# A change to a kernel

A Trainium2 kernel in raw Bass. Each change is traced through the code before it is run; then its result is given, and at the end why.

## The inputs

From the reference program:

~~~python
D_MODEL = 1024
BATCH = 1
SEQ = 512
DEPTH = 1
POOL_WINDOWS = (2, 4, 8, 16)
N_POOL_GROUPS = len(POOL_WINDOWS)
POOL_WIDTH = D_MODEL
POOL_GROUP = POOL_WIDTH // N_POOL_GROUPS
HEAD_DIM = 64
N_Q_HEADS = D_MODEL // HEAD_DIM
N_KV_HEADS = 2
GQA_GROUP = N_Q_HEADS // N_KV_HEADS
WINDOW = 128
BLOCK = 128
ROPE_DIM = HEAD_DIM // 4
ROPE_THETA = 500000.0
Q_WIDTH = N_Q_HEADS * HEAD_DIM
KV_WIDTH = N_KV_HEADS * HEAD_DIM
D_FF = 2816
CONV_WIDTH = 3
EPS = 1e-6
IN_WIDTH = POOL_WIDTH + Q_WIDTH + 2 * KV_WIDTH + 2 * D_MODEL
N_META = 16
GRID_W = 64
DN_HEADS = 4
DN_HEAD_DIM = 128
DN_WIDTH = DN_HEADS * DN_HEAD_DIM
DN_CHUNK = 64
CONV_W = 5
AT_Q_HEADS = 8
AT_KV_HEADS = 2
AT_HEAD_DIM = 64
AT_WIDTH = AT_Q_HEADS * AT_HEAD_DIM
AT_KV_WIDTH = AT_KV_HEADS * AT_HEAD_DIM
Q_BLOCK = 128
ROPE_THETA_2 = 10000.0
ROPE_AXIS_DIM = AT_HEAD_DIM // 2
D_FF_2 = 4 * D_MODEL
MIX_WIDTH = DN_WIDTH + AT_WIDTH
IN_COLS = 4 * DN_WIDTH + 4 * DN_HEADS + AT_WIDTH + 2 * AT_KV_WIDTH
def setup_inputs(seed=0):
    out = dict(first_inputs(seed))
    for name, value in second_inputs(seed + 1).items():
        if name != "x":
            out[name + "_2"] = value
    return out
def setup_inputs(seed=0):
    import zlib
    import numpy as np
    out = dict(_drawn_inputs(seed))
    spreads = {}
    factors = {'q_norm': 8.0,
     'k_norm': 8.0,
     'sinks': 53.69,
     'conv_b': 3.098,
     'dn_out_norm_2': 11.736,
     'q_norm_2': 24.29,
     'k_norm_2': 24.654,
     'norm_mix_pre_2': 2.869,
     'norm_mix_post_2': 4.116,
     'norm_mlp_pre_2': 15.132,
     'norm_mlp_post_2': 57.929}
    for name, (base, spread) in spreads.items():
        noise = np.random.default_rng([zlib.crc32(name.encode()), seed]).standard_normal(out[name].shape)
        drawn = base * np.exp(spread * noise) if base else spread * noise
        out[name] = __import__('jax').numpy.asarray(drawn.astype(out[name].dtype))
    for name, factor in factors.items():
        out[name] = (out[name] * factor).astype(out[name].dtype)
    return out
~~~

## The kernel

This version passes the check below. Parts that the changes do not touch are left out, as marked.

~~~python
from contextlib import ExitStack
import concourse.bass as bass
import numpy as np
from concourse import mybir
P = 128
F32 = mybir.dt.float32
F32R = mybir.dt.float32r
I32 = mybir.dt.int32
ALU = mybir.AluOpType
ACT = mybir.ActivationFunctionType
AX = mybir.AxisListType.X
T = 512
META = 16
L = META + T
HALF = L // 2
D = 1024
KT = D // P
# ... lines 18 to 20 left out
FF2 = 4 * D
FT2 = FF2 // P
NB = T // P
NLEV = 6
# ... lines 25 to 48 left out
_C = [("ident", P), ("blk64", P), ("rot2", P), ("swap", P), ("upto_f", P), ("upto_b", P),
      ("lev_f", (NLEV + 1) * P), ("lev_b", (NLEV + 1) * P),
      ("rows_f", NLEV + 1), ("rows_b", NLEV + 1)]
# ... lines 52 to 58 left out
def constants():
# ... lines 60 to 77 left out
    for n in range(NLEV + 1):
        b = 1 << n
        row, col = i[:, None] // b, i[None, :] // b
        lev.append(((row % 2 == 1) & (col == row - 1)).astype(np.float32))
    put("lev_f", np.concatenate([m.T for m in lev], 1))
    put("lev_b", np.concatenate(lev, 1))
    put("rows_f", np.stack([-((i >> n) % 2 == 0).astype(np.float32) for n in range(NLEV + 1)], 1))
    put("rows_b", np.stack([-((i >> n) % 2 == 1).astype(np.float32) for n in range(NLEV + 1)], 1))
    c1 = np.zeros((P, NC1), np.float32)
    for m in range(P):
        if m % 64 < 8:
            c1[m + 8, m] = -1.0
        elif m % 64 < 16:
            c1[m - 8, m] = 1.0
    k = np.arange(256)
    ok = (k[None, :] <= i[:, None] + P) & (i[:, None] + P - k[None, :] < P)
    c1[:, P:P + 256] = np.where(ok, 0.0, -1e30)
    for g, w in enumerate((2, 4, 8, 16)):
        c1[:, P + 256 + 16 * g:P + 272 + 16 * g] = np.minimum(np.arange(16) + 1, w)
    inv = np.float32(500000.0) ** (-np.arange(0, 16, 2, dtype=np.float32) / np.float32(16))
    c1[:, NC1 - 1] = np.where(i % 64 < 16, inv[i % 8], 0.0)
    t = np.arange(T)
    freqs = np.float32(10000.0) ** (-np.arange(16, dtype=np.float32) / np.float32(16))
    ang = np.zeros((P, L), np.float32)
    for m in range(P):
        x = (t // 64 if m % 64 < 32 else t % 64).astype(np.float32)
        ang[m, META:] = x * freqs[m % 16]
    return c, c1, np.concatenate([np.cos(ang), np.sin(ang)], 1).astype(np.float32)
def wait(eng, sem, value):
    if isinstance(value, int) and value <= 0:
        return
    eng.wait_ge(sem, value)
PE_M = ["A", "T", "P1", "XY1", "P2", "XY2", "P3", "XY3", "KV", "VN", "OS"]
DVE_M = ["D", "E", "X", "XY1", "XY2", "XY3", "KV", "O"]
# ... lines 112 to 124 stand in the diff
                f"XY{_n}": 25.5 + 9.5 * (_n - 1), f"XY{_n}v": 28.5 + 9.5 * (_n - 1)})
def in_order(meta, real, engine=""):
    work = [(100 * (st + d / 2) + DUE.get(name + engine, DUE.get(name)), st, d, name)
            for st in range(NB) for d in range(2) for name in real]
    return [(-1, d, name) for name in meta for d in range(2)] + [w[1:] for w in sorted(work, key=lambda w: w[0])]
class Steps:
    def __init__(self, eng, sem, base=0):
        self.eng, self.sem, self.base, self.n = eng, sem, base, 0
    def __call__(self, ins):
        ins.then_inc(self.sem, 1)
        self.n += 1
    def settle(self):
        self.eng.wait_ge(self.sem, self.base + self.n)
def build(nc, w_stream, w_ba, x_t, vec, cst, cst1, cst2, pos, out):
    ctx = ExitStack()
    with ctx:
        def sb(name, shape, dt=F32):
            return ctx.enter_context(nc.sbuf_tensor(name, shape, dt))
        def sem(name):
            return ctx.enter_context(nc.semaphore(name))
        ps = ctx.enter_context(nc.psum_tensor("ps", [P, 8, 512], F32))
        raw = [sb(f"raw{i}", [P, 8, P]) for i in range(2)]
        w_hi = [sb(f"w_hi{i}", [P, 8, P], F32R) for i in range(4)]
        w_lo = [sb(f"w_lo{i}", [P, 8, P], F32R) for i in range(4)]
        xT = sb("xT", [P, KT, L])
        h_hi = sb("h_hi", [P, KT, L], F32R)
# ... lines 151 to 157 left out
        arena = sb("arena", [P, AC])
# ... lines 159 to 212 left out
        DQ, DK, DV = ar(4, L), ar(4, L), ar(4, L)
# ... lines 214 to 216 left out
        G, BETA, BH, NBE, KD, EGL, GCC = (ar(5, 8) for _ in range(7))
# ... lines 218 to 230 left out
        lane = [{n: ar(4, P) for n in ("EM", "QE", "QD", "AT", "X", "Y", "P")} for _ in range(2)]
        ST = [ar(4, P) for _ in range(2)]
        head_sq = [lane[0][n].rearrange("p a b -> p (a b)") for n in ("EM", "X", "Y", "P")]
# ... lines 234 to 253 left out
        S = {n: sem(n) for n in names}
        dn_pe = [sem(f"dn_pe{i}") for i in range(2)]
        dn_v = [sem(f"dn_v{i}") for i in range(2)]
        dn_a = [sem(f"dn_a{i}") for i in range(2)]
        dn_p = [sem(f"dn_p{i}") for i in range(2)]
# ... lines 259 to 272 left out
        REAL = slice(META, L)
# ... lines 274 to 276 left out
        def _(sp):
            sp.dma_start(xT[:, 0:4, :], x_t[:, 0:4, :]).then_inc(S["x_loaded0"], 16)
            def load(i):
                for j in range(4):
                    if j >= 2:
                        sp.wait_ge(split_done[j - 2], i + 1)
                    elif not isinstance(i, int) or i > 0:
# ... lines 284 to 294 left out
                    sp.dma_start(rot1, cst1[:, 0:P]).then_inc(S["misc_loaded"], 16)
                    sp.dma_start(band[:], cst1[:, P:]).then_inc(S["misc_loaded"], 16)
                    sp.dma_start(posi, pos).then_inc(S["misc_loaded"], 16)
            N_FIRST = -(-U_AT2 // 4)
            rep(sp, N_FIRST, load)
            sp.wait_ge(S["h_ready"], 32)
            sp.dma_start(arena[:, p4 + 2 * L + 640:p4 + 4 * L + 640], cst2).then_inc(S["c2_loaded"], 16)
            sp.dma_start(wba32, w_ba).then_inc(S["ba_loaded"], 16)
            with sp.Fori(N_FIRST, N_UNITS // 4, 1) as i:
                load(i)
            for f in range(KT):
                sp.wait_ge(S["x_ready"], 24 + f + 1)
                sp.dma_start(out[:, f, :], xT[:, f, REAL]).then_inc(S["out_done"], 16)
            sp.wait_ge(S["out_done"], 16 * KT)
        @block.gpsimd
        def _(pool):
            def split(i):
                for j in range(4):
                    pool.wait_ge(raw_ready[j % 2], 16 * (2 * i + j // 2 + 1))
                    if not isinstance(i, int) or i > 0:
                        pool.wait_ge(unit_done[j], i)
                    pool.nop(nofuse=True)
                    pool.wait_ge(S["ones_ready"], 1)
                    pool.tensor_scalar(w_hi[j][:], raw[j % 2][:], 1.0, 1.0, ALU.mult, ALU.mult).then_inc(S["pool_step"], 1)
                    pool.wait_ge(S["pool_step"], 4 * i + j + 1)
                    pool.tensor_tensor(w_lo[j][:], raw[j % 2][:], w_hi[j][:], ALU.subtract).then_inc(split_done[j], 1)
            n = U_OUT2 // 4 + 1
# ... lines 322 to 330 stand in the diff
                            pool.wait_ge(dn_pe[d], pe_at(st, f"P{lev - 1}"))
                        pool.tensor_tensor(b["EM"], b["AT"], m.unsqueeze(1).to_broadcast([P, 4, P]), ALU.mult).then_inc(dn_p[d], 1)
            with pool.Fori(n, N_UNITS // 4, 1) as i:
                split(i)
        @block.scalar
        def _(act):
            step = Steps(act, S["act_step"])
            def a(o, i, f, **kw):
                return nc.scalar.activation(o, i, f, **kw)
            def square(n, f, src, cols):
                wait(act, S["sq_used"], 8 * n + f - 1)
                a(n_sq[:, f % 2, 0:cols], src, ACT.Square).then_inc(S["sq_ready"], 1)
            def inverse_root(src, tmp, dst, scale, bias, done):
                step(a(tmp, src, ACT.Ln, scale=scale, bias=bias))
                step.settle()
                a(dst, tmp, ACT.Exp, scale=-0.5).then_inc(done, 1)
            def log_set():
                act.preload_act_table_set("natural_log_exp_and_others")
            def root(n, src, w):
                if n in (1, 3):
                    act.wait_ge(S["sum_done"], (n + 1) // 2)
                else:
                    act.wait_ge(S["sq_used"], 8 * (n + 1))
                inverse_root(src, w(n_rs), w(n_ri), 1.0 / D, vcol("eps"), S["rs_ready"])
            def first(x):
                return x[:, 0:T]
            def high(n, cols):
                for f in range(KT):
                    act.wait_ge(S["hn_ready"], parts_before(n) + f + 1)
                    a(h_hi[:, f, cols], n_h[:, f % 2, 0:cols.stop - cols.start], ACT.Copy).then_inc(S["hi_ready"], 1)
# ... lines 361 to 369 left out
            a(rope_c, ab, ACT.Sin, scale=-1.0, bias=vcol("half_pi")).then_inc(S["rope_ready"], 1)
            for f in range(8):
                product(act, U_POOLIN + f)
                a(U[:, f, REAL], ps[:, f % 2, :], ACT.Copy).then_inc(S["tile_read"], 1)
            def qk_in(t, n, u, gain):
# ... lines 375 to 380 left out
                a(qgb[:, t % 2, :], ps[:, n % 2, :], ACT.Copy, scale=gain).then_inc(S["tile_read"], 1)
# ... lines 382 to 387 left out
            a(vT, ps[:, 1, :], ACT.Copy).then_inc(S["tile_read"], 1)
            qk_root(0)
            for t in range(1, 9):
                qk_in(t, 9 + t, U_Q + t - 1, vcol("q_norm"))
                if t == 1:
                    act.wait_ge(S["kb_done"], 1)
                    a(KB, ps[:, 6, :], ACT.Copy).then_inc(S["kb_ready"], 1)
                    act.wait_ge(S["v_turned"], 1)
                    a(vtok.rearrange("p a b -> p (a b)"), ps[:, 7, :], ACT.Copy).then_inc(S["v_ready"], 1)
# ... lines 397 to 399 left out
            def pooled_out(k):
                product(act, U_PM + k)
                for j in range(4):
                    a(U[:, 4 * k + j, REAL], ps[:, 2 + j, :], ACT.Copy, scale=vcol("pool_scale", 4 * k + j)).then_inc(S["pm_read"], 1)
            def gate(i):
# ... lines 405 to 409 left out
                if i < 8:
                    a(GA[:, i, :], ps[:, i % 2, :], ACT.Tanh, scale=0.5, bias=vcol("b_gate", 8 + i)).then_inc(S["tile_read"], 1)
                else:
                    wait(act, S["gp_done"], i - 9)
                    a(tg[:, i % 2, :], ps[:, i % 2, :], ACT.Tanh, scale=0.5, bias=vcol("b_gate", i - 8)).then_inc(S["tile_read"], 1)
# ... lines 415 to 425 left out
            def turned(n):
                act.wait_ge(S["pT_ready"], n + 1)
                wait(act, S["pv_done"], n)
                if n >= 4:
                    a(pT[:, 0, :], ps[:, 4, :], ACT.Copy)
                a(pT[:, 1, :], ps[:, 5, :], ACT.Copy).then_inc(S["pT_copied"], 1)
# ... lines 432 to 445 left out
            def up(i):
                for h in range(2):
                    j = 2 * i + h
                    for e, dst in ((0, cg), (1, cv)):
# ... lines 450 to 455 left out
                        a(dst[:, h, :], ps[:, q, :], ACT.Identity, scale=V[:, ds(j + VOFF["conv_w"] + 2 * 2 * FT + e * FT)],
# ... lines 457 to 460 left out
            def m_high(src, n0, cnt):
                def body(i):
                    for j in range(4):
# ... lines 464 to 468 left out
                        a(g_hi[:, j, :], src[:, ds(k), :].rearrange("p a b -> p (a b)"), ACT.Copy).then_inc(S["ms_hi"], 1)
# ... lines 470 to 476 left out
            for j in range(2):
                act.wait_ge(unit_done[(us + j) % 4], ring_before(us, j, 5))
                a(g_hi[:, j, :], M1[:, 20 + j, :], ACT.Copy).then_inc(S["ms_hi"], 1)
# ... lines 480 to 487 left out
            a(wba_hi[:, :, 0:16], wba32, ACT.Copy).then_inc(S["ba_split"], 1)
# ... lines 489 to 492 left out
            def k2_in(t, n, u, gain):
# ... lines 494 to 499 left out
                a(flat(val2[t % 2]), two(n), ACT.Copy, scale=gain).then_inc(S["t2_read"], 1)
# ... lines 501 to 506 left out
            a(flat(x5[:, 1, 0:L]), two(1), ACT.Copy).then_inc(S["t2_read"], 1)
# ... lines 508 to 510 left out
            a(flat(AKB), ps[:, 4:6, 0:HALF], ACT.Copy).then_inc(S["kb2_ready"], 1)
            act.wait_ge(S["v2_turned"], 1)
            a(avtok[:, 0:4, :].rearrange("p a b -> p (a b)"), ps[:, 6, :], ACT.Copy)
            a(avtok[:, 4, :], ps[:, 7, 0:P], ACT.Copy).then_inc(S["v2_ready"], 1)
# ... lines 515 to 519 left out
            a(bat.rearrange("p (a b) -> p a b", a=2), ps[0:16, 0:2, 0:HALF], ACT.Copy).then_inc(S["bat_ready"], 1)
# ... lines 521 to 523 left out
            a(tb[0], ps[:, 7, 0:80].rearrange("p (a b) -> p a b", b=16)[:, :, 0:8], ACT.Tanh, scale=0.5)
            log_set()
            a(tb[2], tb[2], ACT.Exp, scale=-1.0)
            a(small2[:, 8:16], V[:, VOFF["a_log"]:VOFF["a_log"] + 8], ACT.Exp).then_inc(S["tab_ready"], 1)
            act.wait_ge(S["ba_ready"], 2)
            a(NBE, tb[3], ACT.Ln).then_inc(S["tab_ready"], 1)
# ... lines 530 to 533 left out
            a(EGL, gl, ACT.Exp)
            a(tb[1], gc, ACT.Exp)
            a(KD, KD, ACT.Exp).then_inc(S["tab_ready"], 1)
# ... lines 537 to 540 left out
            def turned2(n):
                act.wait_ge(S["pT2_ready"], n + 1)
                wait(act, S["o2_done"], n)
                a(ppT[:, 0:4, :].rearrange("p a b -> p (a b)"), ps[:, 6, :], ACT.Copy)
                a(ppT[:, 4, :], ps[:, 7, 0:P], ACT.Copy).then_inc(S["pT2_copied"], 1)
            def dn_copy(d):
                product(act, U_DN2 + d)
                if d >= 12:
                    a(DZ[:, d - 12, 0:HALF - META], two(d)[:, 0, META:HALF], ACT.Copy)
                    a(DZ[:, d - 12, HALF - META:T], two(d)[:, 1, :], ACT.Copy).then_inc(S["t2_read"], 1)
                    return
                wait(act, S["dn_c"], d - 1)
                a(flat(x5[:, d % 2, 2:L + 2]), two(d), ACT.Copy).then_inc(S["t2_read"], 1)
                wait(act, S["dn_c"], d)
                act.wait_ge(S["t2_read"], 6 + d + 1)
                a(y5, x5[:, d % 2, 2:L + 2], ACT.Copy, scale=vcol("dconv", 24 + d)).then_inc(S["c_act"], 1)
            def dn_tanh(d):
                wait(act, S["dn_c"], d)
                act.wait_ge(S["dn_dve"], d + 1)
                a(e5, y5, ACT.Tanh, scale=0.5).then_inc(S["c_act"], 1)
# ... lines 561 to 568 left out
            for n in range(32):
# ... lines 570 to 579 left out
                elif d < 12:
# ... lines 581 to 583 left out
            dn_root(7)
            product(act, U_DN2 + 15)
            act.wait_ge(S["o2_read"], 16)
            for f in range(4):
                a(h_hi[:, 4 + f, REAL], AQ[:, f, :], ACT.Copy).then_inc(S["att_hi"], 1)
            if True:
                if True:
                    for st, d, name in in_order(ACT_M, ACT_R, "a"):
                        b, L0, L2 = lane[d], 4 * d, 4 * d + 2
                        r = slice(0, META if st < 0 else P)
                        w = META if st < 0 else P
                        if name == "E" and d == 0 and st >= 0:
                            act.wait_ge(S["t2_read"], 22)
                            wait(act, S["z_done"], st)
                            a(tz, DZ[:, st, :], ACT.Tanh, scale=0.5).then_inc(S["z_tanh"], 1)
                        if name == "E":
                            act.wait_ge(dn_v[d], dve_at(st, "D"))
                            if st >= 0:
                                a(b["QE"], ps[:, L0, :].rearrange("p (a b) -> p a b", b=P), ACT.Exp)
                            a(b["EM"][r, :, 0:w], b["EM"][r, :, 0:w], ACT.Exp).then_inc(dn_a[d], 1)
                        elif name[0] == "P":
                            act.wait_ge(dn_pe[d], pe_at(st, name))
                            if st < 0:
                                a(b["P"][r, :, 0:w], ps[r, L0, 0:4 * w].rearrange("p (a b) -> p a b", b=w), ACT.Copy
                                  ).then_inc(dn_a[d], 1)
                            else:
# ... lines 610 to 615 stand in the diff
            log_set()
            act.wait_ge(dn_v[0], dve_at(NB - 1, "O"))
            act.wait_ge(dn_v[1], dve_at(NB - 1, "O"))
            for h in range(4):
                a(head_sq[h], OD[:, h, :], ACT.Square).then_inc(S["on_sq"], 1)
            def head_high(h):
                act.wait_ge(S["hn_ready"], parts_before(4) + h + 1)
                a(h_hi[:, h, REAL], n_h[:, h % 2, 0:T], ACT.Copy).then_inc(S["hi_ready"], 1)
            for h in range(4):
                act.wait_ge(S["on_ss"], h + 1)
                inverse_root(ps[:, 2 + h, :], head_sq[h], head_sq[h], 1.0 / P, vcol("eps"), S["on_rs"])
                if h:
                    head_high(h - 1)
            head_high(3)
            mixb = F2
            for f in range(KT):
                product(act, U_OUT2 + f)
                if f == 0:
                    act.wait_ge(S["h_ready"], parts_before(5))
                a(mixb[:, f, :], ps[:, f % 2, :], ACT.Copy)
                square(3, f, ps[:, f % 2, :], T)
            root(3, ps[:, 7, :], first)
            for f in range(KT):
                act.wait_ge(S["x_ready"], 16 + f + 1)
                square(4, f, xT[:, f, REAL], T)
            root(4, ps[:, 7, :], first)
# ... lines 642 to 660 left out
        def _(pe):
# ... lines 662 to 758 left out
            def scores(n):
                blk, g, par = n // 4, n // 2 % 2, n % 2
# ... lines 761 to 763 left out
                c = slice((blk - 1) * P, (blk + 1) * P) if blk else slice(0, P)
                for m in range(4):
                    o = 256 * (m % 2) + (0 if blk else P)
                    last = mm(ps[:, 2 + m // 2, o:256 * (m % 2) + 256], Q[r, 4 * g + m, blk * P:(blk + 1) * P], K[r, c],
                              start=True, stop=True)
                last.then_inc(S["s_ready"], 1)
            def turn(n):
                blk = n // 4
                pe.wait_ge(S["p_ready"], n + 1)
                wait(pe, S["pT_copied"], n)
                for kb in range(0 if blk else 1, 2):
# ... lines 775 to 778 left out
            def values(n):
                blk, g, par = n // 4, n // 2 % 2, n % 2
                pe.wait_ge(S["pT_copied"], n + 1)
                wait(pe, S["o_read"], n // 2 - 1)
                kbs = range(0 if blk else 1, 2)
                for kb in kbs:
                    last = mm(ps[64 * par:64 * par + 64, 6 + n // 2 % 2, :], vtok[:, blk - 1 + kb, 64 * g:64 * g + 64],
# ... lines 786 to 804 left out
            def up(i):
                for q in range(4):
                    if isinstance(i, int) and q < 2:
                        if q == 0:
                            tile_pair(U_UP, 2, [[ps[:, 0, :]], [ps[:, 1, :]]])
                        continue
# ... lines 811 to 865 left out
            for b in range(5):
                c0 = META + P * b if b < 4 else 0
                last = nc.tensor.transpose(ps[:, 6 + b // 4, (b % 4) * P:(b % 4) * P + P], x5[:, 1, c0:c0 + P], cst_ap("ident"))
# ... lines 869 to 882 left out
            for b in range(5):
                c0 = META + P * b if b < 4 else 0
                last = nc.tensor.transpose(ps[:, 7, 16 * b:16 * b + 16], bat[:, c0:c0 + P], cst_ap("ident")[0:16, 0:16])
            last.then_inc(S["ba_done"], 1)
            def scores2(n):
                blk, h = n // 8, n % 8
# ... lines 889 to 892 left out
                for c in range(2):
                    last = mm(ps[:, 4 + c, 0:HALF], AQ[r, h // 2, blk * P:(blk + 1) * P], K[r, halves[c]], start=True, stop=True)
                last.then_inc(S["s2_ready"], 1)
            def turn2(n):
# ... lines 897 to 899 left out
                for b in range(5):
                    c0 = META + P * b if b < 4 else 0
                    last = nc.tensor.transpose(ps[:, 6 + b // 4, (b % 4) * P:(b % 4) * P + P],
                                               pp[n % 2][:, c0:c0 + P], cst_ap("ident"))
                last.then_inc(S["pT2_ready"], 1)
            def values2(n):
# ... lines 906 to 909 left out
                for b in range(5):
                    r = slice(0, P if b < 4 else META)
# ... lines 912 to 944 left out
            mm(sums[:, 4, :], cst_ap("upto_f")[0:META, :], G[0:META, 4, :], start=True, stop=True)
            last = mm(ps[:, 6, 72:80], ones[0:META, :], G[0:META, 4, :], start=True, stop=True)
# ... lines 947 to 963 left out
            if True:
                if True:
                    for st, d, name in in_order(PE_M, PE_R):
                        meta = st < 0
                        w = META if meta else P
                        r = slice(0, w)
                        b = lane[d]
                        L0, L1, L2, L3 = (ps[:, 4 * d + n, :] for n in range(4))
                        blk = 4 if meta else (3 - st if d else st)
                        c0 = 0 if meta else META + P * blk
                        cols = slice(c0, c0 + w)
                        U_ = cst_ap("upto_b" if d and not meta else "upto_f")
                        prev = pe_at(st, name) - 1
                        def hd(bank, h, w=w):
                            return bank[r, h * w:(h + 1) * w]
                        if name == "A":
                            wait(pe, dn_v[d], dve_at(st - 1, "O") if st > 0 else (dve_at(-1, "O") if st == 0 else 0))
                            for h in range(4):
                                gb = G[r, blk, 4 * d + h:4 * d + h + 1].to_broadcast([w, w])
                                bb = BETA[r, blk, 4 * d + h:4 * d + h + 1].to_broadcast([w, w])
                                mm(hd(L0, h) if meta else L0[:, h * P:(h + 1) * P], gb, U_[r, r], start=True, stop=True)
                                mm(hd(L1, h), bb, cst_ap("ident")[r, r], start=True, stop=True)
                                mm(hd(L2, h), DK[:, h, cols], DK[:, h, cols], start=True, stop=True)
                                last = mm(hd(L3, h), DK[:, h, cols], DQ[:, h, cols], start=True, stop=True)
                        elif name == "T":
                            pe.wait_ge(dn_v[d], dve_at(st, "E"))
                            for h in range(4):
                                if meta:
                                    last = mm(hd(L2, h), b["X"][r, h, r], cst_ap("ident")[r, r], start=True, stop=True)
                                else:
                                    last = nc.tensor.transpose(hd(L2, h), b["X"][:, h, :], cst_ap("ident"))
                        elif name[0] == "P":
# ... lines 996 to 1002 stand in the diff
                        elif name[:2] == "XY":
                            n = int(name[2:])
                            pe.wait_ge(dn_a[d], act_at(st, f"P{n}"))
                            final = n == (3 if meta else NLEV)
                            for h in range(4):
                                if not final:
                                    mm(hd(L1, h), b["Y"][r, h, r], b["P"][r, h, r], start=True, stop=True)
                                last = mm(hd(L2, h), b["P"][r, h, r], b["Y"][r, h, r], start=True, stop=True)
                        elif name == "KV":
                            pe.wait_ge(dn_v[d], dve_at(st, "XY3" if meta else "XY6"))
                            kc = slice(c0, c0 + P)
                            for h in range(4):
                                nc.tensor.transpose(L0[:, h * P:(h + 1) * P], DK[:, h, kc], cst_ap("ident"))
                                last = nc.tensor.transpose(L3[:, h * P:(h + 1) * P], DV[:, h, kc], cst_ap("ident"))
                        elif name == "KS":
                            for h in range(4):
                                last = mm(L1[:, h * P:(h + 1) * P], DK[:, h, cols], ST[d][:, h, :], start=True, stop=True)
                        elif name == "VN":
                            pe.wait_ge(dn_v[d], dve_at(st, "KV" if meta else "R"))
                            R = b["X"] if meta else b["P"]
                            for h in range(4):
                                last = mm(L2[r, h * P:(h + 1) * P], b["Y"][r, h, r], R[r, h, :], start=True, stop=True)
                        elif name == "OS":
                            pe.wait_ge(dn_a[d], act_at(st, "VN"))
                            for h in range(4):
                                hc = slice(h * P, (h + 1) * P)
                                if not meta:
                                    mm(L3[:, hc], ST[d][:, h, :], b["QE"][:, h, :], start=True, stop=False)
                                    mm(L3[:, hc], b["EM"][:, h, :], b["QD"][:, h, :], start=False, stop=True)
                                last = mm(L0[:, hc], b["AT"][r, h, :], b["EM"][r, h, :], start=True, stop=True)
                        last.then_inc(dn_pe[d], 1)
# ... lines 1034 to 1046 left out
            def up2(i):
                for q in range(4):
                    if isinstance(i, int) and q < 2:
                        if q == 0:
                            tile_pair(U_UP2, 5, [[ps[:, 0, :]], [ps[:, 1, :]]])
                        continue
# ... lines 1053 to 1066 left out
        def _(dve):
            v = nc.vector
            step = Steps(dve, S["dve_step"])
# ... lines 1070 to 1088 left out
            v.memset(U[:, :, 0:META], 0.0)
# ... lines 1090 to 1104 left out
            step(v.tensor_scalar(ab, ab, big, None, ALU.add))
# ... lines 1106 to 1109 left out
            for c, dst in ((6.28125, nrd), (0.0019340515136718750, ang), (1.2556659146e-06, nrd)):
                step(v.scalar_tensor_tensor(out=dst, in0=ab, scalar=-c, in1=src, op0=ALU.mult, op1=ALU.add))
# ... lines 1112 to 1118 left out
            def windows(g):
# ... lines 1120 to 1123 left out
                for n in range(g + 1):
                    dst = (W0, W1)[n % 2]
                    lo = 2 * d - 1
                    step(v.tensor_tensor(dst[:, :, lo:L], src[:, :, lo:L], src[:, :, lo - d:L - d], ALU.add))
# ... lines 1128 to 1130 left out
                cnt = cnt16[:, 16 * g:16 * g + 16].unsqueeze(1).to_broadcast([P, 2, 16])
                step(v.tensor_tensor(other[:, :, 0:16], src[:, :, META:META + 16], cnt, ALU.mult))
                step.settle()
                step(v.tensor_tensor(u2[:, :, META:META + 16], other[:, :, 0:16], u2[:, :, META:META + 16], ALU.subtract))
                v.scalar_tensor_tensor(out=u2[:, :, META + 16:L], in0=src[:, :, META + 16:L], scalar=1.0 / d,
                                       in1=u2[:, :, META + 16:L], op0=ALU.mult, op1=ALU.subtract).then_inc(S["win_ready"], 1)
# ... lines 1137 to 1145 left out
            def qk(t):
# ... lines 1147 to 1154 left out
                step(v.tensor_tensor(t1, t1, t2, ALU.add))
# ... lines 1156 to 1176 left out
            def masked_max(n):
# ... lines 1178 to 1182 left out
                m = band[:, lo:256].unsqueeze(1).to_broadcast([P, 4, 256 - lo])
                v.tensor_tensor(s, ps[:, 2:4, :].rearrange("p a (b c) -> p (a b) c", c=256)[:, :, lo:256], m, ALU.add
# ... lines 1185 to 1193 left out
                v.tensor_tensor(small[:, b + 4:b + 8], small[:, b:b + 4], hs, ALU.add).then_inc(S["mx_ready"], 1)
            def normalise(n):
# ... lines 1196 to 1200 left out
                step(v.tensor_tensor(den, den, small[:, b + 12:b + 16], ALU.add))
# ... lines 1202 to 1204 left out
                v.tensor_tensor(s, s, den.unsqueeze(2).to_broadcast([P, 4, 256 - lo]), ALU.mult).then_inc(S["p_ready"], 1)
            def gate_pool(i):
                dve.wait_ge(S["tile_read"], 26 + i + 1)
                dve.wait_ge(S["pm_read"], 8)
                v.scalar_tensor_tensor(out=U[:, i, REAL], in0=tg[:, i % 2, :], scalar=1.0, in1=U[:, i, REAL],
                                       op0=ALU.add, op1=ALU.mult).then_inc(S["gp_done"], 1)
            def attn_out(n):
                blk, g = n // 4, n // 2 % 2
                dve.wait_ge(S["pv_done"], n + 1)
                dve.wait_ge(S["tile_read"], 18 + 4 * g + 4)
                ga = GA[:, 4 * g:4 * g + 4, blk * P:(blk + 1) * P]
                v.scalar_tensor_tensor(out=ga, in0=ga, scalar=1.0, in1=ps[:, 6 + n // 2 % 2, :].rearrange("p (a b) -> p a b", b=P),
                                       op0=ALU.add, op1=ALU.mult).then_inc(S["o_read"], 1)
# ... lines 1218 to 1231 left out
            def mixed(f, dst):
# ... lines 1233 to 1236 left out
                v.scalar_tensor_tensor(out=dst, in0=GA[:, f, :], scalar=0.5, in1=U[:, f, REAL], op0=ALU.mult, op1=ALU.add
                                       ).then_inc(S["hn_ready"], 1)
            parts(1, REAL, mixed)
            def add_squares(n, f):
# ... lines 1241 to 1245 left out
                v.tensor_tensor(n_rs[:, 0:T], n_rs[:, 0:T] if f > 1 else n_sq[:, 0, 0:T], n_sq[:, f % 2, 0:T], ALU.add
                                ).then_inc(S["sq_used"], 2 if f == 1 else 1)
            for f in range(KT):
                product(dve, U_OUT + f)
                v.tensor_tensor(xT[:, f, REAL], xT[:, f, REAL], ps[:, f % 2, :], ALU.add).then_inc(S["x_ready"], 1)
# ... lines 1251 to 1255 left out
            def up(i):
                for h in range(2):
                    j = 2 * i + h
                    for e, dst in ((0, cg), (1, cv)):
# ... lines 1260 to 1262 left out
                        v.scalar_tensor_tensor(out=dst[:, h, 1:T], in0=ps[:, q, 0:T - 1], scalar=V[:, ds(j + (w + 2 * FT))],
                                               in1=dst[:, h, 1:T], op0=ALU.mult, op1=ALU.add).then_inc(S["dve_up"], 1)
                        dve.wait_ge(S["dve_up"], 4 * i + q + 1)
                        v.scalar_tensor_tensor(out=dst[:, h, 2:T], in0=ps[:, q, 0:T - 2], scalar=V[:, ds(j + w)],
                                               in1=dst[:, h, 2:T], op0=ALU.mult, op1=ALU.add).then_inc(S["up_read"], 1)
# ... lines 1268 to 1286 left out
            for f in range(KT):
                v.tensor_tensor(xT[:, f, REAL], xT[:, f, REAL], ps[:, f, :], ALU.add).then_inc(S["x_ready"], 1)
            dve.wait_ge(S["rs_ready"], 3)
            parts(3, slice(0, L), gained("mix_pre", slice(0, L)))
            some = cst_ap("ident").unsqueeze(1).to_broadcast([P, KT, P])
# ... lines 1292 to 1298 left out
            for t in range(5):
# ... lines 1300 to 1306 left out
                step(v.tensor_tensor(y5, y5, x5[:, 0, 0:L], ALU.add))
# ... lines 1308 to 1316 left out
            def row(name):
                return V[:, VOFF[name]:VOFF[name] + 8].unsqueeze(1).to_broadcast([P, 5, 8])
            step(v.tensor_tensor(tb[1], a_ps, row("dt_bias"), ALU.add))
# ... lines 1320 to 1324 left out
            v.tensor_scalar(tb[3], tb[2], 1.0, None, ALU.add).then_inc(S["ba_ready"], 1)
# ... lines 1326 to 1335 left out
            step(v.tensor_tensor(GCC, GCC, tb[1], ALU.add))
            step.settle()
            dve.wait_ge(S["tab_ready"], 2)
            step(v.tensor_tensor(GCC, GCC, NBE, ALU.add))
            step.settle()
            v.scalar_tensor_tensor(out=G, in0=GCC, scalar=-1.0, in1=small2[:, 8:16].unsqueeze(1).to_broadcast([P, 5, 8]),
                                   op0=ALU.mult, op1=ALU.mult).then_inc(S["ba_ready"], 1)
            step(v.tensor_scalar(BETA, tb[0], 0.5, 0.5, ALU.mult, ALU.add))
# ... lines 1344 to 1348 left out
            v.tensor_tensor(KD, ps[:, 6, 40:80].rearrange("p (a b) -> p a b", b=8), GCC, ALU.subtract).then_inc(S["ba_ready"], 1)
            dve.wait_ge(S["tab_ready"], 3)
            step(v.scalar_tensor_tensor(out=NBE, in0=tb[1], scalar=-1.0, in1=BETA, op0=ALU.mult, op1=ALU.mult))
# ... lines 1352 to 1362 left out
            def out2(n):
                if n % 2:
                    dve.wait_ge(S["o2_done"], n + 1)
                    blk, h = n // 8, n % 8
                    v.tensor_copy(AQ[:, h // 2, blk * P:(blk + 1) * P], ps[:, 7, 256:256 + P]).then_inc(S["o2_read"], 1)
            def conv(d):
                dve.wait_ge(S["c_act"], 2 * d + 1)
                dve.wait_ge(S["pads_ready"], 1)
                for n, j in enumerate((0, 1, 3, 4)):
                    ins = v.scalar_tensor_tensor(out=y5, in0=x5[:, d % 2, j:j + L], scalar=vcol("dconv", 12 * j + d), in1=y5,
                                                 op0=ALU.mult, op1=ALU.add)
# ... lines 1374 to 1378 left out
            def silu(d):
                dve.wait_ge(S["dn_dve"], d + 1)
                dve.wait_ge(S["c_act"], 2 * d + 2)
                v.scalar_tensor_tensor(out=(DQ, DK, DV)[d // 4][:, d % 4, :], in0=e5, scalar=1.0, in1=y5, op0=ALU.add,
                                       op1=ALU.mult).then_inc(S["dn_c"], 1)
            def dn_square(d):
                x = (DQ if d < 4 else DK)[:, d % 4, :]
                wait(dve, S["dn_ss"], d - 1)
                v.tensor_tensor((s5, y5)[d % 2], x, x, ALU.mult).then_inc(S["dn_sq"], 1)
            def conv_norm(d):
                dst = (DQ if d < 4 else DK)[:, d % 4, :]
# ... lines 1390 to 1416 left out
            if True:
                if True:
                    for st, d, name in in_order(DVE_M, DVE_R, "v"):
                        meta = st < 0
                        w = META if meta else P
                        r = slice(0, w)
                        b = lane[d]
                        L0, L1, L2, L3 = (ps[:, 4 * d + n, :].rearrange("p (a b) -> p a b", b=P) for n in range(4))
                        if meta:
                            S0, S1, S2, S3 = (ps[r, 4 * d + n, 0:4 * w].rearrange("p (a b) -> p a b", b=w) for n in range(4))
                        else:
                            S0, S1, S2, S3 = L0, L1, L2, L3
                        blk = 4 if meta else (3 - st if d else st)
                        c0 = META + P * blk
                        EM, X, Y, AT = (b[n][r, :, r] for n in ("EM", "X", "Y", "AT"))
                        U_ = cst_ap("upto_b" if d and not meta else "upto_f")[r, r].unsqueeze(1).to_broadcast([w, 4, w])
                        eye = cst_ap("ident")[r, r].unsqueeze(1).to_broadcast([w, 4, w])
                        def level(n):
                            m = cst_ap("lev_b" if d and not meta else "lev_f", P, P * n)
                            return m[r, r].unsqueeze(1).to_broadcast([w, 4, w])
                        def col(t, w2):
                            return t[r, blk, 4 * d:4 * d + 4].unsqueeze(2).to_broadcast([w, 4, w2])
                        if name == "X" and d == 0 and not meta:
                            dve.wait_ge(S["z_tanh"], st + 1)
                            v.scalar_tensor_tensor(out=DZ[:, st, :], in0=tz, scalar=1.0, in1=DZ[:, st, :], op0=ALU.add,
                                                   op1=ALU.mult).then_inc(S["z_done"], 1)
                        if name == "D":
                            dve.wait_ge(dn_pe[d], pe_at(st, "A"))
                            if st == 0:
                                step(v.memset(b["P"], 0.0))
                            step(v.tensor_tensor(EM, S0, col(GCC, w), ALU.subtract))
                            step.settle()
                            last = v.tensor_scalar(EM, EM, 0.0, None, ALU.min)
                        elif name == "E":
# ... lines 1451 to 1457 stand in the diff
                            step(v.tensor_tensor(AT, S2, EM, ALU.mult))
                            step.settle()
                            step(v.tensor_tensor(AT, AT, S1, ALU.mult))
                            step.settle()
                            step(v.tensor_tensor(X, AT, level(0), ALU.mult))
                            step.settle()
                            last = v.tensor_tensor(Y, eye, X, ALU.subtract)
                        elif name == "X":
                            dve.wait_ge(dn_pe[d], pe_at(st, "T"))
                            if meta:
                                step(v.tensor_tensor(EM, AT, level(1), ALU.mult))
                            last = v.tensor_tensor(X, eye, S2, ALU.subtract)
                        elif name[:2] == "XY":
                            n = int(name[2:])
                            dve.wait_ge(dn_pe[d], pe_at(st, name))
                            if meta:
                                if n < 3:
                                    step(v.tensor_tensor(X, X, S1, ALU.subtract))
                                    step(v.tensor_tensor(EM, AT, level(n + 1), ALU.mult))
                                last = v.tensor_tensor(Y, Y, S2, ALU.subtract)
                            else:
                                if n < NLEV:
                                    x = pair_half(X, n, d)
                                    step(v.tensor_tensor(x, x, pair_half(S1, n, d), ALU.subtract))
                                y = pair_half(Y, n, 1 - d)
                                last = v.scalar_tensor_tensor(out=y, in0=pair_half(S2, n, 1 - d),
                                                              scalar=cst_ap("rows_b" if d else "rows_f", 1, n), in1=y,
                                                              op0=ALU.mult, op1=ALU.add)
# ... lines 1486 to 1500 stand in the diff
                                last = v.tensor_copy(ST[d], L0)
                            else:
                                o = OD[:, :, blk * P:(blk + 1) * P]
                                if st < 2:
# ... lines 1505 to 1514 stand in the diff
                step(v.scalar_tensor_tensor(out=DZ[:, f, :], in0=OD[:, f, :], scalar=vcol("dn_norm"), in1=DZ[:, f, :],
                                            op0=ALU.mult, op1=ALU.mult))
            step.settle()
            def heads(f, dst):
                dve.wait_ge(S["on_rs"], f + 1)
                v.tensor_tensor(dst, DZ[:, f, :], head_sq[f], ALU.mult).then_inc(S["hn_ready"], 1)
            parts(4, REAL, heads, 4)
            mixb = F2
            def add_normed(src, name, f):
                step(v.scalar_tensor_tensor(out=src[:, f, :], in0=src[:, f, :], scalar=vcol(name, f), in1=n_ri[:, 0:T],
                                            op0=ALU.mult, op1=ALU.mult))
                step.settle()
                v.tensor_tensor(xT[:, f, REAL], xT[:, f, REAL], src[:, f, :], ALU.add).then_inc(S["x_ready"], 1)
            for f in range(KT):
                add_squares(3, f)
            dve.wait_ge(S["rs_ready"], 4)
            for f in range(KT):
                add_normed(mixb, "mix_post", f)
            dve.wait_ge(S["rs_ready"], 5)
            parts(5, REAL, gained("mlp_pre", REAL))
            def up2(i):
                for q in range(4):
                    dve.wait_ge(S["relu_ready"], 4 * i + q + 1)
                    v.tensor_tensor(M2[:, ds(4 * i + q), :].rearrange("p a b -> p (a b)"), rb[:, q, :], rb[:, q, :], ALU.mult
                                    ).then_inc(S["m2_ready"], 1)
            rep(dve, FT2 // 4, up2)
            dve.wait_ge(S["m2_ready"], FT2)
# ... lines 1542 to 1558 left out
def kernel(**inputs):
    import concourse.bacc as _bacc
    from concourse.bass_utils import run_bass_kernel_spmd as _run
    I = {k: np.asarray(v) for k, v in inputs.items()}
    w_in, w_up, w_in2 = I["w_in"][0], I["w_up"][0], I["w_in_2"][0]
    t_in = _tiles(w_in)
    t_up = np.stack([_tiles(w_up[:, :FF]), _tiles(w_up[:, FF:])], 1).reshape(2 * FT, P, D)
    pool = I["w_pool"][0].reshape(2, 2, 2, P, 2, P).transpose(0, 3, 1, 4, 2, 5).reshape(2, P, D)
    t_at = _tiles(w_in2[:, 2064:2832])
    stream = np.concatenate([
        t_in[0:8], t_in[16:18], t_in[8:16], pool, t_in[26:34], t_in[18:26], _tiles(I["w_out"][0]), t_up,
        I["w_down"][0].reshape(FT, P, D), t_at[4:6], t_at[0:4], _tiles(w_in2[:, 0:2048]), _tiles(I["w_out_2"][0]),
        _tiles(I["w_up_2"][0]), I["w_down_2"][0].reshape(FT2, P, D)])
# ... lines 1572 to 1594 left out
    return r.results[0]["out_0"].transpose(2, 1, 0).reshape(1, T, D)
~~~

## The check

Each version is built for the chip and then run in the instruction-level simulator with its race detector on. The run must end, and the outputs must be finite and agree with the reference within bounds. A version can fail by a data race, a semaphore race, a deadlock, NaN or inf, wrong values, a read of memory that it has not written, or a refusal by the build. The simulator fills memory that was never written with NaN and refuses most reads of bytes that still belong to an earlier tile. The race detector takes semaphore waits and drains, with what follows from them, as order. Queue order serves between TensorE's matmuls and transposes, except in the row-tile case below; on another engine it does not order a compute instruction's write after an earlier compute instruction's read, whatever the distance. It also counts as data races, when nothing orders them, two engines on one PSUM bank and 32-partition quadrant, reads included; two matmuls from different row tiles of one tiling mode into one bank and quadrant; and two Pool instructions in which different Q7 cores both read or both write the same 16 partitions, the cores being counted from each operand's start partition. A wait on an engine's compute instruction covers its earlier compute instructions. Most reads of SBUF or PSUM bytes last written under another tensor's name are refused, padding included.

## Change 1, to the kernel above

~~~diff
--- before.py
+++ after.py
@@ -112,13 +112,13 @@
 ACT_M = ["E", "P1", "P2", "P3", "VN"]
 PE_R = ["A", "T"] + [f"{s}{n}" for n in range(1, 7) for s in ("P", "XY")] + ["KV", "KS", "VN", "OS"]
 DVE_R = ["D", "E", "X"] + [f"XY{n}" for n in range(1, 7)] + ["KV", "R", "O"]
-ACT_R = ["E"] + [f"P{n}" for n in range(1, 7)] + ["VN"]
+ACT_R = ["E"] + [f"P{n}" for n in range(1, 7)] + ["KV", "VN"]
 def _stage(meta, real):
     def at(st, name):
         return meta.index(name) + 1 if st < 0 else len(meta) + st * len(real) + real.index(name) + 1
     return at
 pe_at, dve_at, act_at = _stage(PE_M, PE_R), _stage(DVE_M, DVE_R), _stage(ACT_M, ACT_R)
-DUE = {"A": 0, "D": 5, "Ea": 7, "E": 8, "T": 18, "X": 20, "KV": 79, "KVv": 82, "KS": 80, "R": 84, "VN": 87, "VNa": 89, "OS": 91,
+DUE = {"A": 0, "D": 5, "Ea": 7, "E": 8, "T": 18, "X": 20, "KV": 79, "KVv": 82, "KVa": 82, "QE": 21, "KS": 80, "R": 84, "VN": 87, "VNa": 89, "OS": 91,
        "O": 96}
 for _n in range(1, NLEV + 1):
     DUE.update({f"EM{_n}": 22 + 9.5 * (_n - 1) - 2, f"P{_n}": 22 + 9.5 * (_n - 1), f"P{_n}a": 24 + 9.5 * (_n - 1),
@@ -322,9 +322,14 @@
             rep(pool, n, split)
             if True:
                 if True:
-                    for st, d, name in in_order([], [f"EM{n}" for n in range(1, NLEV + 1)]):
+                    for st, d, name in in_order([], ["EM1", "QE"] + [f"EM{n}" for n in range(2, NLEV + 1)]):
+                        b = lane[d]
+                        if name == "QE":
+                            c0 = META + P * (3 - st if d else st)
+                            pool.wait_ge(dn_v[d], dve_at(st, "E"))
+                            pool.tensor_tensor(b["QE"], b["QE"], DQ[:, :, c0:c0 + P], ALU.mult).then_inc(dn_p[d], 1)
+                            continue
                         lev = int(name[2:])
-                        b = lane[d]
                         m = cst_ap("lev_b" if d else "lev_f", P, P * lev)
                         pool.wait_ge(dn_v[d], dve_at(st, "E"))
                         if lev > 1:
@@ -610,6 +615,13 @@
                                 a(pair_half(b["P"], int(name[1:]), d),
                                   pair_half(ps[:, L0, :].rearrange("p (a b) -> p a b", b=P), int(name[1:]), d), ACT.Copy
                                   ).then_inc(dn_a[d], 1)
+                        elif name == "KV":
+                            act.wait_ge(dn_pe[d], pe_at(st, name))
+                            act.wait_ge(dn_p[d], (NLEV + 1) * (st + 1))
+                            blk = 3 - st if d else st
+                            for h in range(4):
+                                k = a(b["AT"][:, h, :], ps[:, L0, h * P:(h + 1) * P], ACT.Copy, scale=KD[:, blk, 4 * d + h:4 * d + h + 1])
+                            k.then_inc(dn_a[d], 1)
                         elif name == "VN":
                             act.wait_ge(dn_pe[d], pe_at(st, name))
                             a(b["EM"][r, :, :], ps[r, L2, :].rearrange("p (a b) -> p a b", b=P), ACT.Copy).then_inc(dn_a[d], 1)
@@ -996,7 +1008,7 @@
                             n = int(name[1:])
                             pe.wait_ge(dn_v[d], dve_at(st, "X" if n == 1 else f"XY{n - 1}"))
                             if not meta:
-                                pe.wait_ge(dn_p[d], NLEV * st + n)
+                                pe.wait_ge(dn_p[d], (NLEV + 1) * st + n + (n > 1))
                             pe.wait_ge(dn_a[d], act_at(st, "E" if n == 1 else f"P{n - 1}"))
                             for h in range(4):
                                 last = mm(hd(L0, h), b["EM"][r, h, r], b["X"][r, h, r], start=True, stop=True)
@@ -1451,7 +1463,7 @@
                             dve.wait_ge(dn_a[d], act_at(st, "E"))
                             step(v.tensor_tensor(EM, EM, U_, ALU.mult))
                             if not meta:
-                                step(v.tensor_tensor(b["QE"], b["QE"], DQ[:, :, c0:c0 + P], ALU.mult))
+                                pass
                             step.settle()
                             if not meta:
                                 step(v.tensor_tensor(b["QD"], S3, EM, ALU.mult))
@@ -1486,15 +1498,19 @@
                         elif name == "KV":
                             dve.wait_ge(dn_pe[d], pe_at(st, "KV"))
                             if not meta:
-                                dve.wait_ge(dn_p[d], NLEV * (st + 1))
-                            step(v.tensor_tensor(b["AT"][r], L0[r], col(KD, P), ALU.mult))
+                                dve.wait_ge(dn_p[d], (NLEV + 1) * (st + 1))
+                            if meta:
+                                step(v.tensor_tensor(b["AT"][r], L0[r], col(KD, P), ALU.mult))
                             last = v.tensor_tensor(b["X"][r], L3[r], col(BH, P), ALU.mult)
                         elif name == "R":
                             dve.wait_ge(dn_pe[d], pe_at(st, "KS"))
                             dve.wait_ge(dn_v[d], dve_at(st, "KV"))
-                            step(v.tensor_tensor(b["P"], L1, col(NBE, P), ALU.mult))
-                            step.settle()
-                            last = v.tensor_tensor(b["P"], b["P"], b["X"], ALU.add)
+                            for h in range(4):
+                                last = v.scalar_tensor_tensor(out=b["P"][:, h, :], in0=L1[:, h, :],
+                                                              scalar=NBE[:, blk, 4 * d + h:4 * d + h + 1], in1=b["X"][:, h, :],
+                                                              op0=ALU.mult, op1=ALU.add)
+                                if h < 3:
+                                    step(last)
                         elif name == "O":
                             dve.wait_ge(dn_pe[d], pe_at(st, "OS"))
                             if meta:
@@ -1505,10 +1521,12 @@
                                     step(v.tensor_copy(o, L3))
                                 else:
                                     step(v.tensor_tensor(o, o, L3, ALU.add))
-                                egl = EGL[:, blk, 4 * d:4 * d + 4].unsqueeze(2).to_broadcast([P, 4, P])
-                                step(v.tensor_tensor(ST[d], ST[d], egl, ALU.mult))
-                                step.settle()
-                                last = v.tensor_tensor(ST[d], ST[d], L0, ALU.add)
+                                for h in range(4):
+                                    last = v.scalar_tensor_tensor(out=ST[d][:, h, :], in0=ST[d][:, h, :],
+                                                                  scalar=EGL[:, blk, 4 * d + h:4 * d + h + 1],
+                                                                  in1=L0[:, h, :], op0=ALU.mult, op1=ALU.add)
+                                    if h < 3:
+                                        step(last)
                         last.then_inc(dn_v[d], 1)
             dve.wait_ge(S["z_done"], 4)
             for f in range(4):
~~~

### Trace

1. Hunks in order.
- Lists: `ACT_R` gains "KV" and `DUE` gains `KVa` 82 and `QE` 21.
- Pool: order is EM1, QE, EM2..EM6. QE multiplies `b["QE"]` by DQ and increments `dn_p[d]`.
- ScalarE KV: four scaled copies from bank L0 into `b["AT"]`, with one increment of `dn_a[d]`.
- PE P: its `dn_p` wait becomes `(NLEV + 1) * st + n + (n > 1)`.
- DVE E: the QE product is dropped.
- DVE KV: its wait is 7·(st+1), and the AT product runs for meta only.
- DVE R: two ops and a settle become four `scalar_tensor_tensor` ops L1·NBE+X into P.
- DVE O: two ops and a settle become four ops ST·EGL+L0 into ST.

2. Pool counts. Does each P wait see its EM? Keys in a lane are EM1 20, QE 21, EM2 29.5 up to EM6 67.5, so per stage the increments are EM1=1, QE=2, EM2=3, EM6=7. PE waits 7st+1 for P1, 7st+3 for P2 and 7st+7 for P6. For st=0 that is 1, 3, 7; for st=2 it is 15, 17, 21; for st=3 it is 22, 24, 28. All agree. The Pool meta list is empty, so the base is 0. Only Pool increments `dn_p`, so no wait can be met by another source.

3. QE data. Writer: ScalarE E, `a(b["QE"], ps[:, L0, :]...Exp)`, before the `dn_a` increment on EM. DVE E waits `act_at(st, "E")`, and Pool waits `dve_at(st, "E")`, so the multiply follows the exp. Reader: PE OS. P2's wait of 7st+3 includes QE, and OS comes later on the PE queue. The next overwrite, ScalarE E at st+1, waits D, which waits A, which waits `dve_at(st, "O")`, which waits OS. The column start `META + P * (3 - st if d else st)` equals the DVE's c0. All operands are SBUF at partition 0, legal on Pool, and the Q7 cores stay on their own partitions.

4. Does ScalarE KV race on AT? Earlier readers are Pool EM1..EM6, covered by the wait `(NLEV + 1) * (st + 1)`, and the DVE inside E, covered since PE KV waits XY6. The later reader, PE OS, waits `act_at(st, "VN")`, which comes after KV on the same engine. The next writer, DVE E, lies behind OS through O and A. Closed.

5. Bank L0. PE KV writes L0 and L3. ScalarE reads L0 after `pe_at(st, "KV")`, while the DVE reads L3 and then L1. The next write to L0 is OS, behind ScalarE VN. The DVE no longer touches L0 before O, which waits OS. No two engines share a bank. The Trainium skill's PSUM page has such pairs collide per bank and quadrant, and here the banks differ.

6. ScalarE counts. One increment per listed name: E, P1..P6, KV, VN make nine, and `act_at` is built from the same list. KD was written by ScalarE's own Exp with `tab_ready`. The DVE waits `tab_ready` 3 before this phase, and ScalarE later waits on `dn_v`, so the scale operand is ordered. `ACT.Copy` with a per-partition scale already stands in `qk_in`.

7. Deadlock? Every wait points to a smaller due: KVa 82 waits PE KV 79 and EM6 67.5; QE 21 waits E 8; P2 at 31.5 waits EM2 at 29.5. Lane offset is 50 on every engine, so all queues follow one order. No cycle.

8. R. The slices `L1[:, h, :]`, `NBE[:, blk, 4 * d + h:...+1]` and `b["X"][:, h, :]` are [128,128], [128,1] and [128,128]. One tensor input is in PSUM. X is covered by `dve.wait_ge(dn_v[d], dve_at(st, "KV"))`. Heads are disjoint. The first three ops go through `step` and the fourth carries `dn_v`. The values equal the old ones. The removed settle guarded P between two ops that are now one.

9. O. Values also agree: ST·EGL+L0 per head, in place. ST was read by PE KS and OS, both behind `pe_at(st, "OS")`. EGL is covered by `tab_ready` 3. The removed block held `step.settle()`. What else did that settle order? It stood after `step(v.tensor_tensor(o, o, L3, ALU.add))`, so it also waited for the write of `o`, a block of OD.

10. Who reads OD next? Inside the loop, block 2 written by lane 1 at st=1 (key 246) is read by lane 0 at st=2 (key 296); D of st=2 in lane 1 (key 255) settles in between, so those are covered. O(3,0) at 396 is followed by R(3,1) at 434, whose wait on `dn_v[1]` for KV covers it.

11. The last trip: O with st=3, d=1, key 446, blk=0. The queue runs: wait OS, `step(o += L3)` writing OD[:, :, 0:128], four ops on ST, `last.then_inc(dn_v[d], 1)`. After the loop comes `dve.wait_ge(S["z_done"], 4)`, then `step(v.scalar_tensor_tensor(out=DZ[:, f, :], in0=OD[:, f, :], ...))`. The diff's context shows these lines adjacent, so no line is hidden there. `z_done` reaches 4 in X of st=3, lane 0 (key 320), long before the O write at 446, so this wait does not cover it. ScalarE waits `dve_at(NB - 1, "O")` for its squares, but the DVE does not. The `step.settle()` comes after the four DZ products.

12. So OD block 0 is written and then read by the DVE with no wait or drain between. In the old text the settle inside O covered exactly that write. Could the four intervening ST ops serve? The Trainium skill's VectorE page reports a measured stale read gone with one intervening op, but also says the DRAIN does not make a same-engine read after a write safe, and the check counts waits and drains as order. Values would probably come out right; the unordered pair remains.

13. Weighing. Counts, banks, shapes and queue order close. The one fault is the lost settle: the final DVE write of OD in O(3,1) against the DZ product's read, present on every schedule. The forecast is a data race on OD; the remaining doubt is whether the detector lets four instructions of distance serve for a read after a write.

Verdict before the run: it fails with a data race (chance of passing: 24 in 100).

### Result

The version failed with a data race.

~~~text
RaceCondition: Single-core race (core 0)
READ(arena) without proper synchronization with prior op WRITE(arena) which is DVE instruction #962, but this READ is only synchronized with DVE instructions through #961.
Prior Instruction I-9721 : DVE TensorTensor wait:S[dn_pe1]>=83 out=[dt.float32@arena_set+10432:[[22080, 128], [512, 4], [1, 128]]] in=[dt.float32@arena_set+10432:[[22080, 128], [512, 4], [1, 128]], dt.float32@ps_set+3584:[[4096, 128], [1, 512]]] op=AluOpType.add  update:S[dve_step]++1
Current Instruction I-9727 : DVE TensorScalarPtr wait:S[z_done]>=4 out=[dt.float32@arena_set+6336:[[22080, 128], [1, 512]]] in=[dt.float32@arena_set+10432:[[22080, 128], [1, 512]], dt.float32@V_set+342:[[349, 128], [1, 1]], dt.float32@arena_set+6336:[[22080, 128], [1, 512]]] op0=AluOpType.mult reverse0=False op1=AluOpType.mult reverse1=False apply_transpose=False is_tensor_scalar_addr=False is_scalar_tensor_tensor=True is_tensor_tensor_scan=False negate_second_output=False  update:S[dve_step]++1
~~~

## Trying a fix

Steps 11 and 12 found this fault: I-9721, DVE #962, is the `o` add of `O` at st=3, d=1, and I-9727 the first `DZ` product. Its `z_done` wait reaches no DVE instruction past #961; one settle before the products supplies the order.

~~~diff
--- before.py
+++ after.py
@@ -1530,4 +1530,5 @@
                         last.then_inc(dn_v[d], 1)
             dve.wait_ge(S["z_done"], 4)
+            step.settle()
             for f in range(4):
                 step(v.scalar_tensor_tensor(out=DZ[:, f, :], in0=OD[:, f, :], scalar=vcol("dn_norm"), in1=DZ[:, f, :],
~~~

The new settle waits for every `dve_step` increment so far, including that of the last `o` add, so all four `DZ` products follow the write. It adds no increment and waits only on earlier DVE work, so no count shifts and no deadlock arises. Inside the loop, later settles and waits cover the other `OD` and `ST` pairs. The remaining risk is a fault hidden by this one, chiefly the unwaited `QE` increment of `dn_p`, which Pool issues in order after `EM1`. Chance of passing: 90 in 100.

The patched version passed the check.

The run confirms that one added settle orders the `OD` read after the last `o` write; the patched version was not run on a chip. It cures the fault and keeps the fused ops; the products also wait for three `ST` ops. A wait on `dn_v[1]` for the last `O` would serve too. The forecast's "unwaited `QE` increment" is wrong: `P2` waits 7st+3, which counts it.

## Why change 1 failed

The check and its message supply the deciding rule: on the DVE, a read after an earlier write needs a wait or an explicit drain, or an order that follows from these. Before the change, the `step.settle()` between the two state-update ops in `O` gave that order. The Trainium skill's VectorE page agrees that the pipeline flush after each DVE op, which it calls DRAIN, is no fence, but in its measured cases one intervening op removed the stale reads; here four intervene, so the values would probably be right on a chip.

The trace in hindsight. The trace's forecast was right. Step 9 decided it by asking what else the removed settle in `O` had ordered, and steps 11 and 12 followed that to the message's pair. Recounting bears out the keys 446 and 320, the PE's `dn_p` waits 22, 24 and 28 for st=3, and nine ScalarE increments per stage. The doubt left in step 13 is settled: the detector does not accept four instructions of distance for a read after a write. The patched version's pass also agrees with steps 2 to 8, which closed the Pool, ScalarE, PSUM and `R` changes. No deciding step rested on left-out lines.

To carry over. When a wait goes from a queue other than TensorE's, as when two dependent ops are fused, list every earlier read and write on that queue that the wait also covered. Then check that another wait or drain, or what follows from them, orders each before the next conflicting access, inside the loop and after its last trip.
